# Semaphore protocol around the `yo` output buffer and the cross-chunk reuse waits of the S5 stage

A Trainium2 kernel in raw Bass, reviewed for correctness before it was run.

## The reference

~~~python
import math
import jax, jax.numpy as jnp
from jax import lax
import numpy as np
D_MODEL = 1024
BATCH = 1
SEQ = 1024
DEPTH = 1
DEC_BATCH = 8
DEC_SEQ = 1
PAST_LEN = 8192
PAGE_SIZE = 128
EPS = 1e-6
D_S5 = D_MODEL // 2
S5_GROUP_CH = 16
S5_GROUPS = D_S5 // S5_GROUP_CH
S5_STATE = 64
D_LRU = D_MODEL // 2
LRU_HEADS = 8
LRU_BW = D_LRU // LRU_HEADS
CONV_W = 4
LRU_C = 8.0
PEER_HEADS = 8
PEER_DQ = 256
PEER_DK = PEER_DQ // 2
N_KEYS = 128
N_EXPERTS = N_KEYS * N_KEYS
PEER_TOPK = 16
PEER_BLOCK = 128
D_IN = D_S5 + 2 * D_LRU + 2 * D_MODEL
SPLITS = (D_S5, D_S5 + D_LRU, D_S5 + 2 * D_LRU, D_S5 + 2 * D_LRU + D_MODEL)
kernel_name = "hybrid_s5_rglru_peer_step"
def rmsnorm(x, g):
    xf = x.astype(jnp.float32)
    y = xf * lax.rsqrt(jnp.mean(xf * xf, axis=-1, keepdims=True) + EPS)
    return (y * g.astype(jnp.float32)).astype(x.dtype)
def linear_scan(a, b, h0):
    b = b.at[:, 0].add(a[:, 0] * h0)
    def comb(l, r):
        al, bl = l
        ar, br = r
        return ar * al, ar * bl + br
    _, h = lax.associative_scan(comb, (a, b), axis=1)
    return h
def complex_linear_scan(a_re, a_im, b_re, b_im, h0_re, h0_im):
    b_re = b_re.at[:, 0].add(a_re[:, 0] * h0_re - a_im[:, 0] * h0_im)
    b_im = b_im.at[:, 0].add(a_re[:, 0] * h0_im + a_im[:, 0] * h0_re)
    def comb(l, r):
        alr, ali, blr, bli = l
        arr, ari, brr, bri = r
        return (arr * alr - ari * ali,
                arr * ali + ari * alr,
                arr * blr - ari * bli + brr,
                arr * bli + ari * blr + bri)
    _, _, h_re, h_im = lax.associative_scan(comb, (a_re, a_im, b_re, b_im), axis=1)
    return h_re, h_im
def s5_branch(u, h0_re, h0_im, lam_re, lam_im, log_dt, b_re, b_im, c_re, c_im, d_skip, w_glu, b_glu):
    f32 = jnp.float32
    Bt, L, _ = u.shape
    uf = u.astype(f32)
    ug = uf.reshape(Bt, L, S5_GROUPS, S5_GROUP_CH)
    dt = jnp.exp(log_dt.astype(f32))[:, None]
    lr, li = lam_re.astype(f32), lam_im.astype(f32)
    mag = jnp.exp(lr * dt)
    abar_re = mag * jnp.cos(li * dt)
    abar_im = mag * jnp.sin(li * dt)
    nr, ni = abar_re - 1.0, abar_im
    den = lr * lr + li * li
    f_re = (nr * lr + ni * li) / den
    f_im = (ni * lr - nr * li) / den
    br, bi = b_re.astype(f32), b_im.astype(f32)
    bb_re = f_re[..., None] * br - f_im[..., None] * bi
    bb_im = f_re[..., None] * bi + f_im[..., None] * br
    bu_re = jnp.einsum('blgh,gph->blgp', ug, bb_re)
    bu_im = jnp.einsum('blgh,gph->blgp', ug, bb_im)
    a_re = jnp.broadcast_to(abar_re, bu_re.shape)
    a_im = jnp.broadcast_to(abar_im, bu_im.shape)
    h_re, h_im = complex_linear_scan(a_re, a_im, bu_re, bu_im,
                                     h0_re.astype(f32), h0_im.astype(f32))
    y = (jnp.einsum('blgp,ghp->blgh', h_re, c_re.astype(f32))
         - jnp.einsum('blgp,ghp->blgh', h_im, c_im.astype(f32)))
    y = y.reshape(Bt, L, D_S5) + d_skip.astype(f32) * uf
    z = jax.nn.gelu(y)
    out = z * jax.nn.sigmoid(z @ w_glu.astype(f32) + b_glu.astype(f32))
    return out.astype(u.dtype), h_re[:, -1], h_im[:, -1]
def rglru_branch(xr, yg, conv_buf, h0, conv_w, conv_b, w_a, b_a, w_x, b_x, lam):
    f32 = jnp.float32
    Bt, L, _ = xr.shape
    xp = jnp.concatenate([conv_buf.astype(xr.dtype), xr], axis=1)
    xc = conv_b + sum(xp[:, k:k + L] * conv_w[k] for k in range(CONV_W))
    new_buf = xp[:, -(CONV_W - 1):]
    xh = xc.astype(f32).reshape(Bt, L, LRU_HEADS, LRU_BW)
    r = jax.nn.sigmoid(jnp.einsum('blhi,hij->blhj', xh, w_a.astype(f32)) + b_a.astype(f32))
    i = jax.nn.sigmoid(jnp.einsum('blhi,hij->blhj', xh, w_x.astype(f32)) + b_x.astype(f32))
    log_a = -LRU_C * r * jax.nn.softplus(-lam.astype(f32))
    a = jnp.exp(log_a)
    b = jnp.sqrt(-jnp.expm1(2.0 * log_a)) * (i * xh)
    h = linear_scan(a.reshape(Bt, L, D_LRU), b.reshape(Bt, L, D_LRU), h0.astype(f32))
    out = h * jax.nn.gelu(yg.astype(f32))
    return out.astype(xr.dtype), h[:, -1], new_buf
def peer(x, w_q, sub_keys, u_tab, v_tab):
    Bt, L, D = x.shape
    T = Bt * L
    pad = (-T) % PEER_BLOCK
    xt = jnp.pad(x.reshape(T, D), ((0, pad), (0, 0)))
    xb = xt.reshape(-1, PEER_BLOCK, D)
    def block(xc):
        q = (xc @ w_q).reshape(PEER_BLOCK, PEER_HEADS, 2, PEER_DK)
        s = jnp.einsum('chsk,hsnk->chsn', q, sub_keys).astype(jnp.float32)
        sv, si = lax.top_k(s, PEER_TOPK)
        cand = sv[:, :, 0, :, None] + sv[:, :, 1, None, :]
        cidx = si[:, :, 0, :, None] * N_KEYS + si[:, :, 1, None, :]
        cs, sel = lax.top_k(cand.reshape(PEER_BLOCK, PEER_HEADS, PEER_TOPK * PEER_TOPK), PEER_TOPK)
        eidx = jnp.take_along_axis(cidx.reshape(PEER_BLOCK, PEER_HEADS, PEER_TOPK * PEER_TOPK), sel, axis=-1)
        g = jax.nn.softmax(cs, axis=-1)
        u = u_tab[eidx]
        act = jax.nn.gelu(jnp.einsum('chkd,cd->chk', u, xc).astype(jnp.float32))
        w = (g * act).astype(xc.dtype)
        return jnp.einsum('chk,chkd->cd', w, v_tab[eidx])
    out = lax.map(block, xb).reshape(-1, D)[:T]
    return out.reshape(Bt, L, D).astype(x.dtype)
def layer(x, h0_re, h0_im, lru_h0, conv_buf,
          w_in, lam_re, lam_im, log_dt, b_re, b_im, c_re, c_im, d_skip, w_glu, b_glu,
          conv_w, conv_b, w_a, b_a, w_x, b_x, lam, w_proj_a, w_proj_b, w_out,
          norm_mix, norm_ffn, w_q, sub_keys, u_tab, v_tab):
    h = rmsnorm(x, norm_mix)
    proj = h @ w_in
    u_s5, x_lru, y_lru, g_a, g_b = jnp.split(proj, SPLITS, axis=-1)
    a_out, s5_re, s5_im = s5_branch(u_s5, h0_re, h0_im, lam_re, lam_im, log_dt,
                                    b_re, b_im, c_re, c_im, d_skip, w_glu, b_glu)
    b_out, lru_h, new_buf = rglru_branch(x_lru, y_lru, conv_buf, lru_h0,
                                         conv_w, conv_b, w_a, b_a, w_x, b_x, lam)
    merged = (jax.nn.sigmoid(g_a) * (a_out @ w_proj_a)
              + jax.nn.sigmoid(g_b) * (b_out @ w_proj_b))
    x = x + merged @ w_out
    x = x + peer(rmsnorm(x, norm_ffn), w_q, sub_keys, u_tab, v_tab)
    return x, (s5_re, s5_im, lru_h, new_buf)
def setup_inputs(seed: int = 0) -> dict:
    key = jax.random.key(seed)
    ks = iter(jax.random.split(key, 48))
    f32 = jnp.float32
    def nrm(shape, scale):
        return scale * jax.random.normal(next(ks), shape, f32)
    n = jnp.arange(S5_STATE, dtype=f32)
    a0 = jax.random.uniform(next(ks), (DEPTH, LRU_HEADS, LRU_BW), f32, 0.9, 0.999)
    base = a0 ** (1.0 / LRU_C)
    return {
        "x_prompt": nrm((BATCH, SEQ, D_MODEL), 1.0),
        "x_sample": nrm((DEC_BATCH, DEC_SEQ, D_MODEL), 1.0),
        "state_s5_re": nrm((DEPTH, DEC_BATCH, S5_GROUPS, S5_STATE), 0.3),
        "state_s5_im": nrm((DEPTH, DEC_BATCH, S5_GROUPS, S5_STATE), 0.3),
        "state_lru_h": nrm((DEPTH, DEC_BATCH, D_LRU), 0.5),
        "state_conv": nrm((DEPTH, DEC_BATCH, CONV_W - 1, D_LRU), 1.0),
        "w_in": nrm((DEPTH, D_MODEL, D_IN), D_MODEL ** -0.5),
        "s5_lam_re": -0.5 + nrm((DEPTH, S5_GROUPS, S5_STATE), 0.01),
        "s5_lam_im": math.pi * n + nrm((DEPTH, S5_GROUPS, S5_STATE), 0.01),
        "s5_log_dt": jax.random.uniform(next(ks), (DEPTH, S5_GROUPS), f32, math.log(1e-3), math.log(1e-1)),
        "s5_b_re": nrm((DEPTH, S5_GROUPS, S5_STATE, S5_GROUP_CH), (2 * S5_GROUP_CH) ** -0.5),
        "s5_b_im": nrm((DEPTH, S5_GROUPS, S5_STATE, S5_GROUP_CH), (2 * S5_GROUP_CH) ** -0.5),
        "s5_c_re": nrm((DEPTH, S5_GROUPS, S5_GROUP_CH, S5_STATE), (2 * S5_STATE) ** -0.5),
        "s5_c_im": nrm((DEPTH, S5_GROUPS, S5_GROUP_CH, S5_STATE), (2 * S5_STATE) ** -0.5),
        "s5_d": 1.0 + nrm((DEPTH, D_S5), 0.1),
        "s5_w_glu": nrm((DEPTH, D_S5, D_S5), D_S5 ** -0.5),
        "s5_b_glu": nrm((DEPTH, D_S5), 0.01),
        "conv_w": nrm((DEPTH, CONV_W, D_LRU), CONV_W ** -0.5),
        "conv_b": nrm((DEPTH, D_LRU), 0.01),
        "lru_w_a": nrm((DEPTH, LRU_HEADS, LRU_BW, LRU_BW), LRU_BW ** -0.5),
        "lru_b_a": nrm((DEPTH, LRU_HEADS, LRU_BW), 0.01),
        "lru_w_x": nrm((DEPTH, LRU_HEADS, LRU_BW, LRU_BW), LRU_BW ** -0.5),
        "lru_b_x": nrm((DEPTH, LRU_HEADS, LRU_BW), 0.01),
        "lru_lam": jnp.log(base) - jnp.log1p(-base),
        "w_proj_a": nrm((DEPTH, D_S5, D_MODEL), D_S5 ** -0.5),
        "w_proj_b": nrm((DEPTH, D_LRU, D_MODEL), D_LRU ** -0.5),
        "w_out": nrm((DEPTH, D_MODEL, D_MODEL), D_MODEL ** -0.5),
        "norm_mix": 1.0 + nrm((DEPTH, D_MODEL), 0.05),
        "norm_ffn": 1.0 + nrm((DEPTH, D_MODEL), 0.05),
        "peer_w_q": nrm((DEPTH, D_MODEL, PEER_HEADS * PEER_DQ), D_MODEL ** -0.5),
        "peer_keys": nrm((DEPTH, PEER_HEADS, 2, N_KEYS, PEER_DK), PEER_DK ** -0.5),
        "peer_u": nrm((DEPTH, N_EXPERTS, D_MODEL), D_MODEL ** -0.5),
        "peer_v": nrm((DEPTH, N_EXPERTS, D_MODEL), PEER_HEADS ** -0.5),
        "norm_final": 1.0 + nrm((D_MODEL,), 0.05),
    }
def reference(x_prompt, x_sample, state_s5_re, state_s5_im, state_lru_h, state_conv,
              w_in, s5_lam_re, s5_lam_im, s5_log_dt, s5_b_re, s5_b_im, s5_c_re, s5_c_im,
              s5_d, s5_w_glu, s5_b_glu, conv_w, conv_b, lru_w_a, lru_b_a, lru_w_x, lru_b_x,
              lru_lam, w_proj_a, w_proj_b, w_out, norm_mix, norm_ffn,
              peer_w_q, peer_keys, peer_u, peer_v, norm_final):
    xp, xs = x_prompt, x_sample
    Bp = xp.shape[0]
    zp_re = jnp.zeros((Bp, S5_GROUPS, S5_STATE), jnp.float32)
    zp_im = jnp.zeros((Bp, S5_GROUPS, S5_STATE), jnp.float32)
    zp_h = jnp.zeros((Bp, D_LRU), jnp.float32)
    zp_conv = jnp.zeros((Bp, CONV_W - 1, D_LRU), xp.dtype)
    new_p = [[], [], [], []]
    new_s = [[], [], [], []]
    for l in range(DEPTH):
        params = (w_in[l], s5_lam_re[l], s5_lam_im[l], s5_log_dt[l], s5_b_re[l], s5_b_im[l],
                  s5_c_re[l], s5_c_im[l], s5_d[l], s5_w_glu[l], s5_b_glu[l],
                  conv_w[l], conv_b[l], lru_w_a[l], lru_b_a[l], lru_w_x[l], lru_b_x[l], lru_lam[l],
                  w_proj_a[l], w_proj_b[l], w_out[l], norm_mix[l], norm_ffn[l],
                  peer_w_q[l], peer_keys[l], peer_u[l], peer_v[l])
        xp, st_p = layer(xp, zp_re, zp_im, zp_h, zp_conv, *params)
        xs, st_s = layer(xs, state_s5_re[l], state_s5_im[l], state_lru_h[l], state_conv[l], *params)
        for j in range(4):
            new_p[j].append(st_p[j].astype(xp.dtype))
            new_s[j].append(st_s[j].astype(xs.dtype))
    y_prompt = rmsnorm(xp, norm_final)
    y_sample = rmsnorm(xs, norm_final)
    s5_re_p = jnp.stack(new_p[0])
    s5_im_p = jnp.stack(new_p[1])
    lru_h_p = jnp.stack(new_p[2])
    conv_p = jnp.stack(new_p[3])
    s5_re_s = jnp.stack(new_s[0])
    s5_im_s = jnp.stack(new_s[1])
    lru_h_s = jnp.stack(new_s[2])
    conv_s = jnp.stack(new_s[3])
    return (y_prompt, y_sample, s5_re_p, s5_im_p, lru_h_p, conv_p, s5_re_s, s5_im_s, lru_h_s, conv_s)
_drawn_inputs = setup_inputs
def setup_inputs(seed=0):
    import zlib
    import numpy as np
    out = dict(_drawn_inputs(seed))
    spreads = {}
    factors = {'s5_lam_re': 16.076, 's5_b_glu': 28.705, 'lru_b_a': 8.0, 'lru_b_x': 8.0}
    for name, (base, spread) in spreads.items():
        noise = np.random.default_rng([zlib.crc32(name.encode()), seed]).standard_normal(out[name].shape)
        drawn = base * np.exp(spread * noise) if base else spread * noise
        out[name] = __import__('jax').numpy.asarray(drawn.astype(out[name].dtype))
    for name, factor in factors.items():
        out[name] = (out[name] * factor).astype(out[name].dtype)
    return out
~~~

## The kernel before

This version passed the check below.

Parts that the change does not touch are left out, as marked.

~~~python
from contextlib import ExitStack
import numpy as np
import concourse.bass as bass
from concourse import mybir
F32 = mybir.dt.float32
U32 = mybir.dt.uint32
I32 = mybir.dt.int32
ALU = mybir.AluOpType
ACT = mybir.ActivationFunctionType
AX = mybir.AxisListType.X
P = 128
D = 1024
KT = D // P
SEQ = 1024
NS = 8
TOK = SEQ + NS
CH = 3
N = TOK // CH
NP_LAST = N - NS
EPS = 1e-6
DB = 512
QT = DB // P
SJ = 16
CONV = 4
HEADS = 8
TOPK = 16
NKEY = 128
RING = 4
SLOTS = 28 + 4 + 8 + 8
ROWS = [(0, 128), (128, 128), (256, N - 256)]
XROWS = 9 * P
NEG = -3.0e38
U_XL, U_U, U_YL, U_GATE, U_GA, U_GB, U_GLU, U_MIX, U_OUT, UNITS = 0, 4, 8, 12, 20, 28, 36, 40, 48, 56
EVACS = 40
# ... lines 35 to 50 left out
def build(nc, i_, o_):
    with ExitStack() as ctx:
        ARENA = 52600
        arena = ctx.enter_context(nc.sbuf_tensor("arena", [P, ARENA], F32))
        psum = ctx.enter_context(nc.psum_tensor("psum", [P, 8, 512], F32))
        x2_dram = nc.dram_tensor("x2_scratch", (XROWS, D), F32, kind="Internal").ap()
        idx_dram = nc.dram_tensor("idx_scratch", (NS, P), U32, kind="Internal").ap()
        g_dram = nc.dram_tensor("g_scratch", (NS, P), F32, kind="Internal").ap()
        hn_dram = nc.dram_tensor("hn_scratch", (NS, D), F32, kind="Internal").ap()
        def sem(name):
            return ctx.enter_context(nc.semaphore(name))
        T = Arena(arena)
# ... lines 63 to 111 left out
        S = Arena(arena, 2 * SJ * N)
# ... lines 113 to 116 left out
        TA, TB = 22, 16
        NT = TA + TB
# ... lines 119 to 124 left out
        W = Arena(arena, lru_at - 3 * QT * N)
# ... lines 126 to 131 left out
        HJ = SJ // 4
        big, big2 = W.take(HJ, TA * TB), W.take(HJ, TA * TB)
        assert W.at <= lru_at + 3 * QT * N
        R = Arena(arena)
# ... lines 136 to 180 left out
        PEER_TOP = R.at
        IDENT_AT = lru_at + 3 * QT * N + RING * D + N
# ... lines 183 to 206 left out
        bu_ok = sem("bu_ok")
        bu_read = sem("bu_read")
        h_ok = sem("h_ok")
        y_mm = sem("y_mm")
        y_ok = sem("y_ok")
        z_ok = sem("z_ok")
        a_ok = sem("a_ok")
# ... lines 214 to 220 left out
        x2n_in = sem("x2n_in")
        x2n_free = sem("x2n_free")
        sq2_ok = sem("sq2_ok")
        ms2_ok = sem("ms2_ok")
        rt2_ok = sem("rt2_ok")
        hn_ok = sem("hn_ok")
        tr_ok = sem("tr_ok")
        hnT_ok = sem("hnT_ok")
        hnc_ok = sem("hnc_ok")
        q_mm, q_ev = sem("q_mm"), sem("q_ev")
        t_mm, t_ev = sem("t_mm"), sem("t_ev")
        s_mm, s_ev = sem("s_mm"), sem("s_ev")
        cs_ok, exp_ok = sem("cs_ok"), sem("exp_ok")
        g_ok = sem("g_ok")
        idx_ok = sem("idx_ok")
        idx_taken = sem("idx_taken")
        pool_at = sem("pool_at")
        dve_at = sem("dve_at")
        u_in = [sem(f"u_in{k}") for k in range(8)]
        v_in = [sem(f"v_in{k}") for k in range(8)]
        u_free = sem("u_free")
        v_free = sem("v_free")
        gelu_ok = sem("gelu_ok")
        w_ok = sem("w_ok")
        dg_ok = sem("dg_ok")
        pv_ok = sem("pv_ok")
        fs_ok, fm_ok, fr_ok = sem("fs_ok"), sem("fm_ok"), sem("fr_ok")
        yo_ok = sem("yo_ok")
        y_out = sem("y_out")
        i8_ok, sc_out, sc_in = sem("i8_ok"), sem("sc_out"), sem("sc_in")
        w8_ok = sem("w8_ok")
        B = psum[:, 2:6, :]
        PB = [psum[:, 0, :], psum[:, 1, :]]
        YB = [psum[:, 6, :], psum[:, 7, :]]
        OUTB = [[psum[:, 0, :], psum[:, 1, :]], [psum[:, 6, :], psum[:, 7, :]], [psum[:, 2, :], psum[:, 3, :]]]
        PV = psum[:, 0:2, :]
        PQ, PT, PSC = psum[:, 2, 0:256], psum[:, 3, 0:256], psum[:, 4, 0:256]
        PX = psum[:, 6:8, :]
        block = ctx.enter_context(nc.Block())
        @block.sync
        def _(sp):
            sp.dma_start(xT, i_["xT"][:, :, 0:N]).then_inc(x_in, 16)
            weights = [i_["w_in"][m] for m in range(28)] + [i_["w_glu"][m] for m in range(4)] \
                + [i_["w_ab"][m] for m in range(8)] + [i_["w_out"][m] for m in range(8)]
            def load_weights(l, c):
                width = weights[l].shape[1]
                sp.dma_start(ring[:, l % RING, 0:width], weights[l]).then_inc(slot_in[l % RING], 16)
            for name, dst in (("lam_re", lre), ("lam_im", lim), ("prm", prm), ("nmix", nmix), ("b_raw", braw),
                              ("c_raw", cT), ("s5_0", s0), ("sconv", sconv), ("slru", slru), ("convw3", convw3)):
                sp.dma_start(dst, i_[name]).then_inc(par_in, 16)
            for g2 in range(2):
                sp.dma_start(ldt[64 * g2:64 * g2 + 64, :], i_["log_dt"][g2].partition_broadcast(64)).then_inc(par_in, 16)
            for l in range(RING):
                load_weights(l, 0)
            sp.dma_start(bd, i_["lru_bd"]).then_inc(bd_in, 16)
            sp.wait_ge(zrow, 1)
            sp.dma_start(x2_dram[TOK:XROWS, :], x_tok[0:XROWS - TOK, 0, :]).then_inc(x2_out, 16)
            def chunk(c, last):
# ... lines 279 to 289 left out
                            sp.dma_start(x_tok[0:rn, tt, :], i_["x_tok"][bass.ds(c * N + r0, rn), :]).then_inc(tok_in, 16)
                if last:
                    sp.wait_ge(y_mm, SJ * CH)
                    for h in range(HEADS):
                        sp.dma_start(wq[:, :, 256 * h:256 * h + 256], i_["w_q"][:, :, 256 * h:256 * h + 256]).then_inc(wq_in[h], 16)
                else:
                    for l in range(RING):
                        sp.wait_ge(unit, UNITS * c + slot_unit(SLOTS - RING + l) + 1)
                        load_weights(l, c)
                for tt, (r0, rn) in enumerate(ROWS):
                    sp.wait_ge(x2_ok, 6 * c + 2 * tt + 2)
                    sp.dma_start(x2_dram[bass.ds(c * N + r0, rn), :], x_tok[0:rn, tt, :]).then_inc(x2_out, 16)
            with sp.Fori(0, CH - 1) as c:
                chunk(c, False)
            chunk(CH - 1, True)
            sp.dma_start(o_["s5_s"], hS).then_inc(st_out, 16)
            sp.dma_start(o_["s5_p"], carr).then_inc(st_out, 16)
            sp.dma_start(o_["lru_p"], lcar).then_inc(st_out, 16)
            sp.dma_start(o_["lru_s"], slru).then_inc(st_out, 16)
            sp.dma_start(o_["conv_p"], xl[:, :, NP_LAST:NP_LAST + 3]).then_inc(st_out, 16)
            sp.dma_start(o_["conv_s"][:, :, 0:2, :], sconv[:, :, 1:3, :]).then_inc(st_out, 16)
            sp.dma_start(o_["conv_s"][:, :, 2, :], xl[:, :, 3 + NP_LAST:3 + N]).then_inc(st_out, 16)
            sp.wait_ge(x2_out, 16 + 48 * CH)
            sp.wait_ge(st_out, 16 * 7)
            sp.dma_start(keys, i_["keys"]).then_inc(pk_in, 16)
            sp.dma_start(nffn, i_["norm_ffn"].partition_broadcast(P)).then_inc(pk_in, 16)
            sp.dma_start(nfin, i_["norm_final"].partition_broadcast(P)).then_inc(pk_in, 16)
            sp.dma_start(x2n, x2_dram[0:P, :]).then_inc(x2n_in, 16)
            with sp.Fori(0, SEQ // P) as i:
                sp.wait_ge(x2n_free, i + 1)
                sp.wait_ge(hn_ok, i + 1)
                sp.dma_start(x2n, x2_dram[bass.ds((i + 1) * P, P), :]).then_inc(x2n_in, 16)
                sp.wait_ge(yo_ok, i + 1)
                sp.dma_start(o_["y_prompt"][bass.ds(i * P, P), :], yo).then_inc(y_out, 16)
            sp.wait_ge(i8_ok, 1)
            sp.dma_start(idx_dram, i8[0:NS].rearrange("p k h -> p (k h)")).then_inc(sc_out, 16)
            sp.dma_start(g_dram, g8[0:NS].rearrange("p k h -> p (k h)")).then_inc(sc_out, 16)
            sp.dma_start(hn_dram, hnn[0:NS, :]).then_inc(sc_out, 16)
            sp.wait_ge(sc_out, 48)
            sp.dma_start(iS, idx_dram.rearrange("t (k h) -> (t k) h", h=HEADS)).then_inc(sc_in, 16)
            sp.dma_start(gS, g_dram.rearrange("t (k h) -> (t k) h", h=HEADS)).then_inc(sc_in, 16)
            for t in range(NS):
                sp.dma_start(hnc[16 * t:16 * t + 16, :], hn_dram[t].partition_broadcast(16)).then_inc(sc_in, 16)
            sp.wait_ge(yo_ok, SEQ // P + 1)
            sp.dma_start(o_["y_sample"], yo[0:NS, :]).then_inc(y_out, 16)
            sp.wait_ge(y_out, 16 * (SEQ // P + 1))
        @block.gpsimd
        def _(pool):
            pool.memset(ident, 0.0).then_inc(cz, 1)
            pool.memset(ones, 1.0).then_inc(const_ok, 1)
            pool.memset(xl[:, :, 0:CONV - 1], 0.0).then_inc(halo_ok, 1)
            pool.wait_ge(cz, 1)
            pool.affine_select(out=ident, in_=ident, compare_op=ALU.not_equal, fill=1.0, base=0,
                               pattern=[[-1, P]], channel_multiplier=1).then_inc(const_ok, 1)
            pool.iota(tau[:, 0:TA], [[TB, TA]], base=0, channel_multiplier=0,
                      allow_small_or_imprecise_dtypes=True).then_inc(const_ok, 1)
            pool.iota(tau[:, TA:NT], [[1, TB]], base=1, channel_multiplier=0,
                      allow_small_or_imprecise_dtypes=True).then_inc(const_ok, 1)
            pool.wait_ge(x2_out, 16 + 48 * CH)
            pool.wait_ge(st_out, 16 * 7)
            pool.iota(iota, [[1, 16]], base=0, channel_multiplier=0,
                      allow_small_or_imprecise_dtypes=True).then_inc(p_const, 1)
            pool.iota(mk, [[-16, NS]], base=0, channel_multiplier=1,
                      allow_small_or_imprecise_dtypes=True).then_inc(p_const, 1)
            def step(H, idxc):
                pool.wait_ge(idx_ok, H + 1)
                pool.sem_inc(pool_at, 1)
                pool.tensor_copy(idxc, idxn).then_inc(idx_taken, 1)
                pool.wait_ge(idx_taken, H + 1)
                pool.sem_inc(pool_at, 1)
                for b in range(4):
                    pool.wait_ge(u_free, 4 * H + b + 1)
                    pool.sem_inc(pool_at, 1)
                    for k in range(4 * b, 4 * b + 4):
                        pool.indirect_dma_start(uring[:, k % 8, :], None, i_["u"],
                                                bass.IndirectOffsetOnAxis(idxc[:, k:k + 1], 0)).then_inc(u_in[k % 8], 16)
                    pool.wait_ge(v_free, 4 * H + b + 1)
                    pool.sem_inc(pool_at, 1)
                    for k in range(4 * b, 4 * b + 4):
                        pool.indirect_dma_start(vring[:, k % 8, :], None, i_["v"],
                                                bass.IndirectOffsetOnAxis(idxc[:, k:k + 1], 0)).then_inc(v_in[k % 8], 16)
            with pool.Fori(0, SEQ // P * HEADS // 2) as pair:
                step(2 * pair, idxc[0])
                step(2 * pair + 1, idxc[1])
            pool.wait_ge(sc_in, 16 * (2 + NS))
            HH = SEQ // P * HEADS
# ... lines 376 to 384 left out
        def _(act):
# ... lines 386 to 400 left out
            def chunk(c, last):
# ... lines 402 to 426 left out
                for q in range(QT):
                    act.wait_ge(y_ok, QT * c + q + 1)
                    af(yS[:, q, :], yS[:, q, :], ACT.Gelu_apprx_tanh).then_inc(z_ok, 1)
                for q in range(QT):
# ... lines 431 to 444 left out
                act.wait_ge(cs_ok, H + 1)
                af(en, esh, ACT.Exp, accum_out=esum).then_inc(exp_ok, 1)
            def prologue(i):
                act.wait_ge(x2n_in, 16 * (i + 1))
                act.wait_ge(hnc_ok, i)
                act.wait_ge(tr_ok, i)
                af(hnn, x2n, ACT.Square, accum_out=ss).then_inc(sq2_ok, 1)
                act.wait_ge(ms2_ok, i + 1)
                af(rt, ss, ACT.Sqrt).then_inc(rt2_ok, 1)
                act.wait_ge(tr_ok, i + 1)
                af(hnT.rearrange("p a b -> p (a b)"), PX.rearrange("p a b -> p (a b)"), ACT.Copy).then_inc(hnT_ok, 1)
            def step(H, soft_next=True):
                score(H + 1, None)
                for b in range(4):
                    act.wait_ge(u_free, 4 * H + b + 3)
                    af(ac[:, b % 2, :], acc[:, b % 2, :], ACT.Gelu_apprx_tanh).then_inc(gelu_ok, 1)
                    act.wait_ge(w_ok, 4 * H + b + 1)
                    act.wait_ge(v_free, 4 * H + b + 1)
                    for k in range(4):
                        ins = af(dg[:, 4 * (b % 2) + k, :], ident, ACT.Copy, scale=wt[:, b % 2, k:k + 1])
                    ins.then_inc(dg_ok, 1)
                    if b == 0:
                        soft(H + 1)
            def final(i, rows):
                if rows == P:
                    act.wait_ge(v_free, 4 * HEADS * (i + 1) + 2)
                else:
                    act.wait_ge(pv_ok, 1)
                act.wait_ge(y_out, 16 * i)
                af(yo[0:rows], PV[0:rows].rearrange("p a b -> p (a b)"), ACT.Square, accum_out=ss2[0:rows]).then_inc(fs_ok, 1)
                act.wait_ge(fm_ok, i + 1)
                af(rt2[0:rows], ss2[0:rows], ACT.Sqrt).then_inc(fr_ok, 1)
            act.wait_ge(x2_out, 16 + 48 * CH)
            act.wait_ge(st_out, 16 * 7)
            act.wait_ge(pk_in, 48)
            act.wait_ge(const_ok, 4)
            act.wait_ge(mix_ok, KT * CH)
            prologue(0)
            score(0, 0)
            soft(0)
            with act.Fori(0, SEQ // P) as i:
                act.wait_ge(u_free, 32 * i + 2)
                act.wait_ge(hn_ok, i + 1)
                af(hnc, hnn, ACT.Copy).then_inc(hnc_ok, 1)
                with act.Fori(0, HEADS - 1) as h:
                    step(i * HEADS + h)
                prologue(i + 1)
                step(i * HEADS + HEADS - 1)
                final(i, P)
            HH = SEQ // P * HEADS
            for h in range(1, HEADS):
                score(HH + h, h)
                soft(HH + h)
            act.wait_ge(u_free, 4 * HH + 3)
            af(acS, accS, ACT.Gelu_apprx_tanh).then_inc(gelu_ok, 1)
            final(SEQ // P, NS)
        @block.vector
        def _(dve):
            V = nc.vector
# ... lines 504 to 533 left out
            MAGIC = 12582912.0
            chain(
                lambda: ts(e0, ldt, -87.0, 88.0, ALU.max, ALU.min),
                lambda: ts(e1, e0, 1.4426950408889634, MAGIC, ALU.mult, ALU.add),
                lambda: ts(e1, e1, MAGIC, None, ALU.subtract),
# ... lines 539 to 553 left out
            chain(
                lambda: ts(zl[2], lam, -1.0),
                lambda: tt(zl[3], lam, zl[2], ALU.min),
                lambda: V.tensor_copy(zl[0], zl[3]),
                lambda: ts(zl[5], zl[2], 0.0, None, ALU.max),
            )
            dve.sem_inc(set_a, 1)
            def bt3(a):
                return a.unsqueeze(2).to_broadcast([P, SJ, NT])
# ... lines 563 to 565 left out
            chain(
# ... lines 567 to 581 left out
                lambda: tt(q1, q1, q2, ALU.add),
                lambda: ts(q0, q0, -3.1415925, 3.1415925, ALU.max, ALU.min),
                lambda: ts(q1, q1, -3.1415925, 3.1415925, ALU.max, ALU.min),
            )
            dve.sem_inc(set_a, 1)
            dve.wait_ge(set_b, 1)
            chain(
# ... lines 589 to 636 left out
            dve.drain()
            dve.sem_inc(bp_ok, 1)
            for part, (x, y, op) in enumerate(((0, 1, ALU.subtract), (1, 0, ALU.add))):
                w0, w1 = b0[:, :, 0:NS], b1[:, :, 0:NS]
# ... lines 641 to 669 left out
            dve.drain()
            dve.sem_inc(bp_ok, 1)
            def two(a):
                return a.unsqueeze(1).to_broadcast([P, 2, N])
            def conv(c, q, last):
# ... lines 675 to 680 left out
                                           op0=ALU.mult, op1=ALU.add)
                    dve.drain()
                if last:
                    V.scalar_tensor_tensor(out=xc[:, q, NP_LAST:N], in0=xl[:, q, 3 + NP_LAST:3 + N],
                                           scalar=convw3[:, q:q + 1], in1=cSmp[:, q], op0=ALU.mult, op1=ALU.add)
                    dve.drain()
                dve.sem_inc(conv_ok, 1)
            def s5(c, j, last):
                even = 2 * (j % 2)
                bu = B[:, even:even + 2, 0:N]
                h = hb[:, j % 3]
                n = NP_LAST if last else N
                dve.wait_ge(bu_ok, SJ * c + j + 1)
                tt(rc, bu, two(cosT[:, j]), ALU.mult)
                if last:
                    tt(hS[:, :, j], pre[:, :, j], bu[:, :, NP_LAST:N], ALU.add)
                tt(rs, bu, two(sinT[:, j]), ALU.mult).then_inc(bu_read, 1)
                dve.drain()
                tt(rv[:, 0], rc[:, 0], rs[:, 1], ALU.add)
                tt(rv[:, 1], rc[:, 1], rs[:, 0], ALU.subtract)
                dve.drain()
                m = mag[:, j:j + 1].to_broadcast([P, n])
                for part in range(2):
                    V.tensor_tensor_scan(rg[:, part, 0:n], m, rv[:, part, 0:n], carr[:, part, j:j + 1], ALU.mult, ALU.add)
                dve.drain()
                tt(rc[:, :, 0:n], rg[:, :, 0:n], cosT[:, j, 0:n].unsqueeze(1).to_broadcast([P, 2, n]), ALU.mult)
                tt(rs[:, :, 0:n], rg[:, :, 0:n], sinT[:, j, 0:n].unsqueeze(1).to_broadcast([P, 2, n]), ALU.mult)
                dve.drain()
                dve.wait_ge(y_mm, SJ * c + max(j - 2, 0))
                tt(h[:, 0, 0:n], rc[:, 0, 0:n], rs[:, 1, 0:n], ALU.subtract)
                tt(h[:, 1, 0:n], rc[:, 1, 0:n], rs[:, 0, 0:n], ALU.add)
                dve.drain()
                if last:
                    V.tensor_copy(h[:, :, n:N], hS[:, :, j])
                V.tensor_copy(carr[:, :, j:j + 1], h[:, :, n - 1:n])
                dve.drain()
                dve.sem_inc(h_ok, 1)
            def lru(c, q, last):
                n = NP_LAST if last else N
                if q == 0:
                    dve.wait_ge(tanh_ok, c + 1)
                r, s, i, a = rT[:, q], sT[:, q], iT[:, q], aT[:, q]
                ts(r, r, 1.0, None, ALU.add)
                tt(i, i, xc[:, q], ALU.mult)
                dve.drain()
                V.reciprocal(r, r)
                dve.drain()
                ts(a, r, 2.0, -1.0)
                tt(s, s, r, ALU.mult)
                dve.drain()
                V.scalar_tensor_tensor(out=i, in0=i, scalar=2.0, in1=s, op0=ALU.mult, op1=ALU.mult)
                dve.drain()
                V.tensor_tensor_scan(hl[:, q, 0:n], a[:, 0:n], i[:, 0:n], lcar[:, q:q + 1], ALU.mult, ALU.add)
                if last:
                    tt(dum, a[:, n:N], slru[:, q], ALU.mult)
                    dve.drain()
                    tt(hl[:, q, n:N], dum, i[:, n:N], ALU.add)
# ... lines 738 to 742 left out
                dve.drain()
                dve.sem_inc(lru_ok, 1)
            def y_tile(c, q):
                dve.wait_ge(y_mm, SJ * c + 4 * q + 4)
                V.scalar_tensor_tensor(out=yS[:, q], in0=uS[:, q], scalar=dskip[:, q:q + 1], in1=YB[q % 2][:, 0:N],
                                       op0=ALU.mult, op1=ALU.add).then_inc(y_ok, 1)
            def chunk(c, last):
                for q in range(QT):
# ... lines 751 to 760 left out
                        y_tile(c, j // 4 - 2)
                y_tile(c, 2)
                y_tile(c, 3)
                for q in range(QT):
                    dve.wait_ge(evac, EVACS * c + U_GLU + q + 1)
                    tt(uS[:, q], yS[:, q], rT[:, q], ALU.mult).then_inc(a_ok, 1)
                for m in range(KT):
                    dve.wait_ge(unit, UNITS * c + U_MIX + m + 1)
                    even = 2 * (m % 2)
                    tt(ga[:, m], B[:, even, 0:N], ga[:, m], ALU.mult)
                    tt(gb[:, m], B[:, even + 1, 0:N], gb[:, m], ALU.mult)
                    dve.drain()
                    tt(hT[:, m], ga[:, m], gb[:, m], ALU.add).then_inc(mix_ok, 1)
                dve.wait_ge(unit, UNITS * (c + 1))
                dve.wait_ge(tok_in, 48 * (c + 1))
                for t, (r0, rn) in enumerate(ROWS):
                    for half in range(2):
                        v = x_tok[0:rn, t, 512 * half:512 * half + 512]
                        tt(v, OUTB[t][half][0:rn], v, ALU.add).then_inc(x2_ok, 1)
            with dve.Fori(0, CH - 1) as c:
                chunk(c, False)
                norm(c + 1)
            chunk(CH - 1, True)
            dve.wait_ge(x2_out, 16 + 48 * CH)
            dve.wait_ge(st_out, 16 * 7)
            dve.wait_ge(p_const, 2)
            dve.wait_ge(pk_in, 48)
            dve.sem_inc(u_free, 2)
            ts(mk2, mk, 0.0, None, ALU.is_ge)
            ts(mk, mk, 16.0, None, ALU.is_lt)
            dve.drain()
            tt(mk2, mk2, mk, ALU.mult)
            dve.drain()
            def topk(H):
                dve.wait_ge(s_ev, H + 1)
                dve.sem_inc(dve_at, 1)
                for s in range(2):
                    V.max(sv[:, s, 0:8], sS[:, s])
                dve.drain()
                for s in range(2):
                    V.max_index(si[:, s, 0:8], sv[:, s, 0:8], sS[:, s])
                    V.match_replace(sM[:, s], sv[:, s, 0:8], sS[:, s], NEG)
                dve.drain()
                for s in range(2):
                    V.max(sv[:, s, 8:16], sM[:, s])
                dve.drain()
                for s in range(2):
                    V.max_index(si[:, s, 8:16], sv[:, s, 8:16], sM[:, s])
                tt(cd, sv[:, 0].unsqueeze(2).to_broadcast([P, 16, 16]),
                   sv[:, 1].unsqueeze(1).to_broadcast([P, 16, 16]), ALU.add)
                dve.drain()
                cf = cd.rearrange("p a b -> p (a b)")
                V.max(ct[:, 0:8], cf)
                dve.drain()
                V.max_index(pos[:, 0:8], ct[:, 0:8], cf)
                V.match_replace(cd2, ct[:, 0:8], cf, NEG)
                dve.drain()
                V.max(ct[:, 8:16], cd2)
                dve.drain()
                V.max_index(pos[:, 8:16], ct[:, 8:16], cd2)
# ... lines 821 to 874 left out
            def final(i, rows):
# ... lines 876 to 880 left out
                V.scalar_tensor_tensor(out=yo[0:rows], in0=PV[0:rows].rearrange("p a b -> p (a b)"),
                                       scalar=rt2[0:rows, 0:1], in1=nfin[0:rows],
                                       op0=ALU.mult, op1=ALU.mult).then_inc(yo_ok, 1)
            prologue(0)
            topk(0)
            softmax(0)
            with dve.Fori(0, SEQ // P) as i:
                dve.wait_ge(hnc_ok, i + 1)
                dve.sem_inc(dve_at, 1)
                with dve.Fori(0, HEADS - 1) as h:
                    step(i * HEADS + h)
# ... lines 892 to 894 left out
            HH = SEQ // P * HEADS
            for h in range(HEADS):
# ... lines 897 to 902 left out
                dve.drain()
                dve.sem_inc(idx_taken, 1)
            dve.sem_inc(i8_ok, 1)
            dve.wait_ge(sc_in, 16 * (2 + NS))
            for h in range(HEADS):
# ... lines 908 to 915 left out
            tt(w8, wS.unsqueeze(2).to_broadcast([P, HEADS, NS]), mk2.unsqueeze(1).to_broadcast([P, HEADS, NS]),
               ALU.mult).then_inc(w8_ok, 1)
            final(SEQ // P, NS)
        @block.tensor
        def _(pe):
            mm = nc.tensor.matmul
            def norm(c):
                pe.wait_ge(x2_ok, 6 * c)
                pe.wait_ge(sq_ok, c + 1)
                for k in range(KT):
                    ins = mm(YB[0][:, 0:N], ones, ga[:, k], start=(k == 0), stop=(k == KT - 1))
                ins.then_inc(ss_ok, 1)
            pe.wait_ge(const_ok, 4)
            norm(0)
            pe.wait_ge(bp_ok, 1)
            for part in range(2):
                for j in range(SJ):
                    o = 32 * (j % 4)
                    ins = mm(psum[o:o + 32, 2 + part, P * (j // 4):P * (j // 4) + P], bp[:, part, j], ident,
                             start=True, stop=True)
            ins.then_inc(bt_mm, 1)
            pe.wait_ge(bd_in, 16)
            pe.wait_ge(par_in, 16 * 12)
            def slot(c, l):
                pe.wait_ge(slot_in[l % RING], 16 * (SLOTS // RING * c + l // RING + 1))
                return ring[:, l % RING, :]
            def project(c, n, l, rhs, k):
                w = slot(c, l)
                if n >= 2:
                    pe.wait_ge(evac, EVACS * c + n - 1)
                for t in range(k):
                    ins = mm(PB[n % 2][:, 0:N], w[:, P * t:P * t + P], rhs[:, t], start=(t == 0), stop=(t == k - 1))
                ins.then_inc(unit, 1)
            def s5_in(c, j):
                o = 32 * (j % 4)
                pe.wait_ge(bu_read, SJ * c + max(j - 1, 0))
                pe.wait_ge(evac, EVACS * c + U_U + j // 4 + 1)
                for part in range(2):
                    ins = mm(B[:, 2 * (j % 2) + part, 0:N], bT[o:o + 32, part, j // 4], uS[o:o + 32, j // 4],
                             start=True, stop=True)
                ins.then_inc(bu_ok, 1)
            def s5_out(c, j):
                o, q = 32 * (j % 4), j // 4
                pe.wait_ge(h_ok, SJ * c + j + 1)
                if j % 4 == 0:
                    pe.wait_ge(y_ok, QT * c + max(q - 1, 0))
                for part in range(2):
                    ins = mm(YB[q % 2][o:o + 32, 0:N], cT[:, part, j], hb[:, j % 3, part], start=(part == 0), stop=(part == 1))
                ins.then_inc(y_mm, 1)
            def chunk(c):
                pe.wait_ge(hT_ok, KT * (c + 1))
                for n in range(U_GATE):
                    project(c, n, n, hT, KT)
                    if n == U_YL:
                        pe.wait_ge(bp_ok, 2)
                    if n > U_YL:
                        s5_in(c, n - U_YL - 1)
                for n in range(U_GATE, U_GA):
                    q, s = divmod(n - U_GATE, 2)
                    if s == 0:
                        pe.wait_ge(conv_ok, QT * c + q + 1)
                    pe.wait_ge(evac, EVACS * c + n - 1)
                    mm(PB[n % 2][:, 0:N], bd[:, q, s], xc[:, q], start=True, stop=True).then_inc(unit, 1)
                for m in range(2 * KT):
                    project(c, U_GA + m, U_YL + 4 + m, hT, KT)
                    if 3 + m < SJ:
                        s5_in(c, 3 + m)
                    s5_out(c, m)
                for q in range(QT):
                    if q == 0:
                        pe.wait_ge(z_ok, QT * (c + 1))
                    project(c, U_GLU + q, 28 + q, yS, QT)
                pe.wait_ge(lru_ok, QT * (c + 1))
                for m in range(KT):
                    w = slot(c, 32 + m)
                    if m == 0:
                        pe.wait_ge(bu_read, SJ * (c + 1))
                        pe.wait_ge(a_ok, QT * (c + 1))
                    if m >= 2:
# ... lines 995 to 1000 left out
                pe.wait_ge(evac, EVACS * (c + 1))
                pe.wait_ge(y_ok, QT * (c + 1))
                for k in range(KT):
                    w = slot(c, 40 + k)
# ... lines 1005 to 1013 left out
            chunk(CH - 1)
            pe.wait_ge(x2_ok, 6 * CH)
            pe.wait_ge(pk_in, 48)
            for h in range(HEADS):
                pe.wait_ge(wq_in[h], 16)
            pe.sem_inc(v_free, 2)
            def score(H, h):
                pe.wait_ge(q_ev, H)
                for k in range(KT):
                    ins = mm(PQ, hnT[:, k], wq[:, k, bass.ds(h * 256, 256)], start=(k == 0), stop=(k == KT - 1))
                ins.then_inc(q_mm, 1)
                pe.wait_ge(q_ev, H + 1)
                for s in range(2):
                    ins = nc.tensor.transpose(PT[:, P * s:P * s + P], qS[:, P * s:P * s + P], ident)
                ins.then_inc(t_mm, 1)
                pe.wait_ge(t_ev, H + 1)
                for s in range(2):
                    ins = mm(PSC[:, P * s:P * s + P], qT[:, s], keys[:, bass.ds(2 * h + s, 1), :].rearrange("p a b -> p (a b)"),
                             start=True, stop=True)
                ins.then_inc(s_mm, 1)
            def prologue(i):
                pe.wait_ge(hn_ok, i + 1)
                pe.wait_ge(hnT_ok, i)
                for k in range(KT):
                    ins = nc.tensor.transpose(PX[:, k // 4, P * (k % 4):P * (k % 4) + P], hnn[:, P * k:P * k + P], ident)
                ins.then_inc(tr_ok, 1)
                pe.wait_ge(hnT_ok, i + 1)
            def start_tile(i):
                pe.wait_ge(yo_ok, i)
                pe.wait_ge(x2n_in, 16 * (i + 1))
                for half in range(2):
                    ins = mm(PV[:, half], ident, x2n[:, 512 * half:512 * half + 512], start=True, stop=False)
                ins.then_inc(x2n_free, 1)
            def step(H, hn, stop):
                score(H + 1, hn)
                for b in range(4):
                    pe.wait_ge(dg_ok, 4 * H + b + 1)
                    for k in range(4 * b, 4 * b + 4):
                        pe.wait_ge(v_in[k % 8], 16 * (2 * H + k // 8 + 1))
                        for half in range(2):
                            ins = mm(PV[:, half], dg[:, k % 8], vring[:, k % 8, 512 * half:512 * half + 512],
                                     start=False, stop=(stop and k == TOPK - 1))
                    ins.then_inc(v_free, 1)
            prologue(0)
            score(0, 0)
            with pe.Fori(0, SEQ // P) as i:
                start_tile(i)
                with pe.Fori(0, HEADS - 1) as h:
                    step(i * HEADS + h, h + 1, False)
                prologue(i + 1)
                step(i * HEADS + HEADS - 1, 0, True)
            HH = SEQ // P * HEADS
            for h in range(1, HEADS):
                pe.wait_ge(s_ev, HH + h)
                score(HH + h, h)
            pe.wait_ge(yo_ok, SEQ // P)
            for half in range(2):
                mm(PV[0:NS, half], ident[:, 0:NS], x2n[:, 512 * half:512 * half + 512], start=True, stop=False)
            pe.wait_ge(w8_ok, 1)
            for h in range(HEADS):
                pe.wait_ge(v_in[h], 16 * (2 * HH + 1))
                for half in range(2):
                    ins = mm(PV[0:NS, half], w8[:, h], vring[:, h, 512 * half:512 * half + 512],
                             start=False, stop=(h == HEADS - 1))
            ins.then_inc(pv_ok, 1)
def kernel(**inputs):
    import concourse.bacc as bacc
    from concourse.bass_utils import run_bass_kernel_spmd
    a = {k: np.asarray(v) for k, v in inputs.items()}
    x = np.concatenate([a["x_prompt"][0], a["x_sample"][:, 0]], axis=0)
    def states(v):
        v = v.reshape((SJ, 2, 64) + v.shape[2:])
        return np.moveaxis(v, 0, 2).reshape((P, SJ) + v.shape[3:])
    def chans(v):
        v = v.reshape(v.shape[:-1] + (-1, P))
        return np.moveaxis(np.moveaxis(v, -1, 0), -1, 1)
    def tiles(w):
        k, m = w.shape
        return w.reshape(k // P, P, m // P, P).transpose(2, 1, 0, 3).reshape(m // P, P, k)
    w_in = tiles(a["w_in"][0])
    order = list(range(4, 8)) + list(range(0, 4)) + list(range(8, 28))
    gate = np.stack([a["lru_w_a"][0], a["lru_w_x"][0]])
    bd = np.zeros((P, QT, 2, P), np.float32)
    c_raw = np.zeros((P, 2, SJ, 32), np.float32)
# ... lines 1098 to 1125 left out
    ins = {f"in_{k}": np.ascontiguousarray(v) for k, v in ins.items()}
    outs = {"y_prompt": (SEQ, D), "y_sample": (NS, D), "s5_s": (P, 2, SJ, NS), "s5_p": (P, 2, SJ),
            "lru_p": (P, QT), "lru_s": (P, QT, NS), "conv_p": (P, QT, 3), "conv_s": (P, QT, 3, NS)}
    nc = bacc.Bacc("TRN2", target_bir_lowering=False, num_devices=1)
    i_ = {k[3:]: nc.dram_tensor(k, v.shape, F32, kind="ExternalInput").ap() for k, v in ins.items()}
    o_ = {k: nc.dram_tensor(f"out_{k}", s, F32, kind="ExternalOutput").ap() for k, s in outs.items()}
# ... lines 1132 to 1144 left out
~~~

## The change

The change removes waits whose threshold is zero on the first trip of a runtime loop. In the S5 stage the first few waits of each chunk go, because an earlier wait in the previous chunk already gives the same guarantee. In the PEER stage `yo_ok` is seeded with one, and every wait on it moves up by one. The direct ACT wait on the DMA semaphore `y_out` becomes a credit semaphore `yo_free`, which SP seeds and then returns after each store has landed.

~~~diff
--- before.py
+++ after.py
@@ -245,8 +245,9 @@
         dg_ok = sem("dg_ok")
         pv_ok = sem("pv_ok")
         fs_ok, fm_ok, fr_ok = sem("fs_ok"), sem("fm_ok"), sem("fr_ok")
         yo_ok = sem("yo_ok")
+        yo_free = sem("yo_free")
         y_out = sem("y_out")
         i8_ok, sc_out, sc_in = sem("i8_ok"), sem("sc_out"), sem("sc_in")
         w8_ok = sem("w8_ok")
         B = psum[:, 2:6, :]
@@ -314,14 +315,17 @@
             sp.dma_start(keys, i_["keys"]).then_inc(pk_in, 16)
             sp.dma_start(nffn, i_["norm_ffn"].partition_broadcast(P)).then_inc(pk_in, 16)
             sp.dma_start(nfin, i_["norm_final"].partition_broadcast(P)).then_inc(pk_in, 16)
             sp.dma_start(x2n, x2_dram[0:P, :]).then_inc(x2n_in, 16)
+            sp.sem_inc(yo_free, 1)
             with sp.Fori(0, SEQ // P) as i:
                 sp.wait_ge(x2n_free, i + 1)
                 sp.wait_ge(hn_ok, i + 1)
                 sp.dma_start(x2n, x2_dram[bass.ds((i + 1) * P, P), :]).then_inc(x2n_in, 16)
-                sp.wait_ge(yo_ok, i + 1)
+                sp.wait_ge(yo_ok, i + 2)
                 sp.dma_start(o_["y_prompt"][bass.ds(i * P, P), :], yo).then_inc(y_out, 16)
+                sp.wait_ge(y_out, 16 * (i + 1))
+                sp.sem_inc(yo_free, 1)
             sp.wait_ge(i8_ok, 1)
             sp.dma_start(idx_dram, i8[0:NS].rearrange("p k h -> p (k h)")).then_inc(sc_out, 16)
             sp.dma_start(g_dram, g8[0:NS].rearrange("p k h -> p (k h)")).then_inc(sc_out, 16)
             sp.dma_start(hn_dram, hnn[0:NS, :]).then_inc(sc_out, 16)
@@ -329,9 +333,9 @@
             sp.dma_start(iS, idx_dram.rearrange("t (k h) -> (t k) h", h=HEADS)).then_inc(sc_in, 16)
             sp.dma_start(gS, g_dram.rearrange("t (k h) -> (t k) h", h=HEADS)).then_inc(sc_in, 16)
             for t in range(NS):
                 sp.dma_start(hnc[16 * t:16 * t + 16, :], hn_dram[t].partition_broadcast(16)).then_inc(sc_in, 16)
-            sp.wait_ge(yo_ok, SEQ // P + 1)
+            sp.wait_ge(yo_ok, SEQ // P + 2)
             sp.dma_start(o_["y_sample"], yo[0:NS, :]).then_inc(y_out, 16)
             sp.wait_ge(y_out, 16 * (SEQ // P + 1))
         @block.gpsimd
         def _(pool):
@@ -469,9 +473,9 @@
                 if rows == P:
                     act.wait_ge(v_free, 4 * HEADS * (i + 1) + 2)
                 else:
                     act.wait_ge(pv_ok, 1)
-                act.wait_ge(y_out, 16 * i)
+                act.wait_ge(yo_free, i + 1)
                 af(yo[0:rows], PV[0:rows].rearrange("p a b -> p (a b)"), ACT.Square, accum_out=ss2[0:rows]).then_inc(fs_ok, 1)
                 act.wait_ge(fm_ok, i + 1)
                 af(rt2[0:rows], ss2[0:rows], ACT.Sqrt).then_inc(fr_ok, 1)
             act.wait_ge(x2_out, 16 + 48 * CH)
@@ -705,9 +709,10 @@
                 dve.drain()
                 tt(rc[:, :, 0:n], rg[:, :, 0:n], cosT[:, j, 0:n].unsqueeze(1).to_broadcast([P, 2, n]), ALU.mult)
                 tt(rs[:, :, 0:n], rg[:, :, 0:n], sinT[:, j, 0:n].unsqueeze(1).to_broadcast([P, 2, n]), ALU.mult)
                 dve.drain()
-                dve.wait_ge(y_mm, SJ * c + max(j - 2, 0))
+                if j >= 3:
+                    dve.wait_ge(y_mm, SJ * c + j - 2)
                 tt(h[:, 0, 0:n], rc[:, 0, 0:n], rs[:, 1, 0:n], ALU.subtract)
                 tt(h[:, 1, 0:n], rc[:, 1, 0:n], rs[:, 0, 0:n], ALU.add)
                 dve.drain()
                 if last:
@@ -785,8 +790,9 @@
             dve.wait_ge(st_out, 16 * 7)
             dve.wait_ge(p_const, 2)
             dve.wait_ge(pk_in, 48)
             dve.sem_inc(u_free, 2)
+            dve.sem_inc(yo_ok, 1)
             ts(mk2, mk, 0.0, None, ALU.is_ge)
             ts(mk, mk, 16.0, None, ALU.is_lt)
             dve.drain()
             tt(mk2, mk2, mk, ALU.mult)
@@ -947,19 +953,20 @@
                     ins = mm(PB[n % 2][:, 0:N], w[:, P * t:P * t + P], rhs[:, t], start=(t == 0), stop=(t == k - 1))
                 ins.then_inc(unit, 1)
             def s5_in(c, j):
                 o = 32 * (j % 4)
-                pe.wait_ge(bu_read, SJ * c + max(j - 1, 0))
+                if j >= 2:
+                    pe.wait_ge(bu_read, SJ * c + j - 1)
                 pe.wait_ge(evac, EVACS * c + U_U + j // 4 + 1)
                 for part in range(2):
                     ins = mm(B[:, 2 * (j % 2) + part, 0:N], bT[o:o + 32, part, j // 4], uS[o:o + 32, j // 4],
                              start=True, stop=True)
                 ins.then_inc(bu_ok, 1)
             def s5_out(c, j):
                 o, q = 32 * (j % 4), j // 4
                 pe.wait_ge(h_ok, SJ * c + j + 1)
-                if j % 4 == 0:
-                    pe.wait_ge(y_ok, QT * c + max(q - 1, 0))
+                if j % 4 == 0 and q >= 2:
+                    pe.wait_ge(y_ok, QT * c + q - 1)
                 for part in range(2):
                     ins = mm(YB[q % 2][o:o + 32, 0:N], cT[:, part, j], hb[:, j % 3, part], start=(part == 0), stop=(part == 1))
                 ins.then_inc(y_mm, 1)
             def chunk(c):
@@ -1038,9 +1045,9 @@
                     ins = nc.tensor.transpose(PX[:, k // 4, P * (k % 4):P * (k % 4) + P], hnn[:, P * k:P * k + P], ident)
                 ins.then_inc(tr_ok, 1)
                 pe.wait_ge(hnT_ok, i + 1)
             def start_tile(i):
-                pe.wait_ge(yo_ok, i)
+                pe.wait_ge(yo_ok, i + 1)
                 pe.wait_ge(x2n_in, 16 * (i + 1))
                 for half in range(2):
                     ins = mm(PV[:, half], ident, x2n[:, 512 * half:512 * half + 512], start=True, stop=False)
                 ins.then_inc(x2n_free, 1)
@@ -1065,9 +1072,9 @@
             HH = SEQ // P * HEADS
             for h in range(1, HEADS):
                 pe.wait_ge(s_ev, HH + h)
                 score(HH + h, h)
-            pe.wait_ge(yo_ok, SEQ // P)
+            pe.wait_ge(yo_ok, SEQ // P + 1)
             for half in range(2):
                 mm(PV[0:NS, half], ident[:, 0:NS], x2n[:, 512 * half:512 * half + 512], start=True, stop=False)
             pe.wait_ge(w8_ok, 1)
             for h in range(HEADS):
~~~

## The check

The check is the build for the chip, then a run in the instruction-level simulator with its race detector on. The run must end, and the outputs must be finite and agree with the reference within bounds. The ways it can end:

A. it passes
B. a data race: two accesses to the same memory (SBUF, PSUM or DRAM) that nothing orders, a PSUM bank conflict among them
C. a semaphore race: a wait that different increments can meet, or an increment or clear that is not ordered with a wait and can change what the wait sees
D. deadlock or hang: instructions wait on each other for ever, whether the build finds the cycle, the simulator stops, or the run times out
E. NaN or inf turns up in an output or on the way
F. wrong values: finite, but they differ from the reference by more than the check allows
G. a read of memory that was never written or still holds another tile's data, or an access out of bounds
H. the build refuses the kernel: no space, an operand or instruction that the hardware rules do not allow, or a check of the builder such as low-precision accumulation
I. the chip stops the program with an error

## The review, before the run

**`yo` buffer (highest risk, new protocol).** ACT writes `yo` as the Square output in `final`, DVE overwrites it, and an SP DMA reads it. ACT now waits on `act.wait_ge(yo_free, i + 1)`.
- SP seeds `yo_free` to 1. It adds 1 per trip, after `sp.wait_ge(y_out, 16 * (i + 1))`.
- `final(0)` needs 1, which is the seed. `final(i)` needs i+1, which exists only after trip i-1 saw its store land.
- `final(8, NS)` needs 9 = 1 + 8, and the eighth credit comes before `sp.wait_ge(i8_ok, 1)`.
- The order is DMA, `y_out`, SP wait, SP increment, ACT wait. DVE's write follows ACT through `fs_ok`/`fr_ok`.

SP is the only incrementer of `yo_free`. Each store is awaited before the next one is issued, so no two DMAs on `y_out` overlap.

**`yo_ok` counts.** DVE seeds 1, then adds 1 per `final`: 9 after the tile loop and 10 after the sample tile.
- SP waits `i + 2`, so trip 0 needs 2, meaning `final(0)` is done. The seed cannot release a store early.
- PE `start_tile(i)` waits `i + 1`, so `final(i-1)` has finished reading PV.
- PE's tail waits 9 and SP's tail waits 10. Both values are reached and neither is early.
- The seed and the later increments come from one in-order engine, the same form as `dve.sem_inc(u_free, 2)`.

All visible waits on `yo_ok` moved together. An unshifted wait in an omitted part would be one too weak, but `yo_ok` only concerns `yo` and PV.

**Deadlock.** `start_tile(0)` now needs the DVE seed. That comes after waits on `x2_out`, `st_out`, `p_const` and `pk_in`, none of which needs `start_tile`. SP's new wait is on its own issued DMA. `final(i)` needs SP trip i-1, which needs `final(i-1)`. SP's next `x2n` load is delayed by one store but is not blocked. There is no cycle.

**`hb`, DVE `s5`, j < 3.** The old threshold was `SJ*c`. The buffers were last read by PE at j = 13, 14 and 15 of chunk c-1. DVE already passed `y_tile(c-1, 3)`, whose wait is `SJ*(c-1) + 4*3 + 4 = SJ*c`. That is the same semaphore, threshold and engine, earlier in program order. For j >= 3 the threshold is unchanged.

**Banks 2–5, PE `s5_in`, j < 2.** The old threshold was again `SJ*c`. PE passed `pe.wait_ge(bu_read, SJ * (c + 1))` at m == 0 of the merge in chunk c-1. The later DVE reads of these banks, for the merge and for `OUTB[2]`, were never covered by `bu_read`. They rest on the `mix_ok` and `x2_ok` paths, which are untouched. `j - 1` for j >= 2 matches the old value.

**Banks 6–7, PE `s5_out`, q < 2.** The old threshold was `QT*c`. PE passed `pe.wait_ge(y_ok, QT * (c + 1))` before the output projection of chunk c-1. The norm and `OUTB[1]` uses of these banks are ordered by `x2_ok` and `hT_ok`, as before. For q = 2 and 3 the threshold is unchanged.

**First trip.** At c = 0 every removed wait was for 0 and ordered nothing, so first use of the buffers and banks is as it was.

**Build.** One more semaphore stays below the 256 on the core, of which some are reserved. `sem_inc` is already used on Pool, DVE and PE. SP's loop gains two affine wait expressions, a small register cost.

**Numerics, shapes, uninitialised reads.** No operand, address or arithmetic changed.

**Least trust.** The `yo_free` relay through SP deserves the least trust. ACT's knowledge that the store has landed is now transitive through a sequencer increment. The wait stands directly before that increment on an in-order sequencer with no datapath work between them, so the ordering holds.

Chances: A 93%, B 2%, C 2%, D 1%, E 0.3%, F 0.5%, G 0.2%, H 0.8%, I 0.2%.

Forecast: A.

## The result

The version passed the check.

## Which parts matter

Each of these was run through the same check:

- the change without its part at lines 318 to 324 (from `with sp.Fori(0, SEQ // P) as i:`) of the kernel before: deadlocked ("DeadlockException: Deadlock detected! / simulate(): machine quiescent with 11 timeline(s) still parked — deadlock: /   core 0 I-1328: parked on DeviceAcquire { device: Engine { engine: Activation, component: WAIT_STAGE }, role: OTHER, parts: DeviceParts { mask: 65535, mode: 0 } }")
- the change without its part at lines 333 to 473 (from `sp.wait_ge(yo_ok, SEQ // P + 1)`) of the kernel before: failed with a data race ("RaceCondition: Single-core race (core 0) / WRITE(arena) without proper synchronization with prior op READ(arena) that updates y_out to 144, but this WRITE only waited on y_out >= 128. The prior op is SDMA packets on HWDGE queue of SP (qSPDynamicHW) engines 0,1,2,3,4,5,6,7 (#227 on engine 0). / Prior Instruction I-497 :  SP DMACopy wait:S[yo_ok]>=9 out=[dt.float32@out_y_sample_set:[[1024, 8], [1, 1024]]] in=[dt.float32@arena_set+40960:[[52600, 8], [1, 1024]]] queue=qSPDynamicHW mode=Copy oob_is_err=True cce_op=AluOpType.bypass single_packet=False ant_dge_")
- the change without its part at lines 951 to 961 (from `pe.wait_ge(bu_read, SJ * c + max(j - 1, 0))`) of the kernel before: passed the check

## Why

**Credits for `yo`.** ACT's Square writes `yo`, DVE overwrites it, and an SP DMA reads it. ACT now waits on `act.wait_ge(yo_free, i + 1)`. SP seeds `yo_free` with 1. Each of its 8 trips adds 1, directly after `sp.wait_ge(y_out, 16 * (i + 1))`.

So `final(i)` for i >= 1 runs only when the store of tile i-1 has landed. `final(8, NS)` needs 9, which is 1 + 8. DVE's write follows ACT through `fs_ok` and `fr_ok`, as far as the printed part shows; the start of DVE's `final` is left out.

The run without lines 318 to 324 shows that these credits are needed. That span covers the insertion points of both `yo_free` increments, so SP would raise it nowhere. It also puts SP's loop wait on `yo_ok` back to `i + 1`.
- The waiter is ACT, in `final`, reached in code order after the last `step` of its first tile.
- The holder is SP, whose increments would have stood before its loop and at the end of each trip.
- ACT waits for a credit SP never gives. DVE's `final` then gets no `fr_ok`, so `yo_ok` stops rising. PE's `start_tile(1)` and SP's next trip stop behind that.

If the seed alone had been kept, with SP's loop wait at `i + 2`, ACT would by the counts stop one tile later (not run). The tool names a parked Activation wait stage but no semaphore.

**The shifted `yo_ok`.** DVE adds 1 before any tile, so the count is 1 + (finals done): 9 after the tile loop and 10 after the sample tile. SP's loop waits `i + 2`, `start_tile(i)` waits `i + 1`, PE's tail waits 9 and SP's tail waits 10. Each names the same event as before the change.

The run without lines 333 to 473 shows the slip. SP's tail is back at 9 while the seed stays, and ACT is back on `y_out, 16 * i`. The count of 9 is reached when the eighth prompt tile is done. The `y_sample` store then leaves before `final(8, NS)` has written `yo`. The tool prints this: the store has `wait:S[yo_ok]>=9` and raises `y_out` to 144, while the conflicting write "only waited on y_out >= 128", which is 16 × 8. In the version that passed, the store waits for 10.

**Dropped waits in the S5 stage.** Each one's old threshold had already been met by an earlier wait on the same semaphore and engine.
- `s5`, j < 3: the old value was `SJ*c`. DVE passed it in `y_tile(c-1, 3)`, where `SJ*(c-1) + 4*3 + 4` equals `SJ*c`.
- `s5_in`, j < 2: the old value was `SJ*c`. PE passed `pe.wait_ge(bu_read, SJ * (c + 1))` in chunk c-1.
- `s5_out`, q < 2: the old value was `QT*c`. PE passed `pe.wait_ge(y_ok, QT * (c + 1))` in chunk c-1.

At c = 0 all three values were zero. For later j and q the thresholds are the old ones. Had a guard started one step too late, for example `j >= 4` on `hb`, then j = 3 would overwrite slot 0 with no wait on the matmul of j = 0 in the same chunk (not run).

The run without lines 951 to 961 restores the two PE waits and also passes. The check therefore does not depend on that part.

**Not settled.** No run isolates the DVE `y_mm` guard, the DVE seed of `yo_ok`, SP's shifted loop wait on `yo_ok`, or the two shifted PE waits on `yo_ok`. The second run reverts two waits at once. The count alone shows the tail wait to be too weak. Whether the old ACT wait would pass beside a tail wait of 10 is not run.

## On a chip

The pass covers the simulator's ordering rules; no run on a chip is shown. The DMA skill page says that only a semaphore's full 16 means the data has landed, and that two DMAs in flight sharing one semaphore can satisfy a wait early. By the code, SP awaits each `yo` store on `y_out` before issuing the next, so that hazard does not arise for this buffer.

## The review in hindsight

The forecast was right. Two steps decided it. The first was counting the `yo_free` credits to the end ("`final(8, NS)` needs 9 = 1 + 8"). The second was giving every `yo_ok` wait its new meaning after the seed ("PE's tail waits 9 and SP's tail waits 10. Both values are reached and neither is early").

The runs bear on both. Without SP's part the credits never come and the machine stops. With SP's tail wait back at 9, the sample store races with the write of `yo`. The review's remark that an unshifted wait "would be one too weak" is what that second run shows.

For the S5 stage, the review found the earlier wait that made each dropped one redundant. The pass agrees. The run with the PE waits restored adds that, in this check, they make no difference. Its "least trust" entry named only the credit relay. The moved tail wait carried a comparable risk, but the review had already worked it out with numbers, so this is no real flaw.

## What to carry to other kernels

When a semaphore is seeded, list every wait on it and restate what event each threshold now means, the tail after the loop included. One wait left unshifted is met one event early, and here that was a data race. When a direct wait becomes a credit, count the seed plus one credit per trip against the last consumer's threshold, since credits that never come leave the machine deadlocked. Before dropping a wait, check that the same engine has already passed the same semaphore at the same or a higher value on every trip, that nothing clears or lowers the semaphore in between, and that a first-trip threshold of zero ordered nothing.
